# A change to a kernel

A Trainium2 kernel in raw Bass. Each change is traced through the code before it is run; then its result is given, and at the end why.

## The inputs

From the reference program:

~~~python
D_MODEL = 1024
BATCH = 1
SEQ = 1024
DEPTH = 1
DEC_BATCH = 8
DEC_SEQ = 8
PAST_LEN = 8192
PAGE_SIZE = 128
H_A = 4
DK_A = 128
DV_A = 128
CONV_A = 4
CHUNK_A = 64
H_B = 4
DH_B = 128
H_IDX = 8
D_IDX = 64
TOPK_MAX = 256
Q_BLOCK = 128
N_BUCKETS = 32
MAX_DIST = 2048
D_FF = 2816
CONV_F = 3
EPS = 1e-6
QKV_A = H_A * (2 * DK_A + DV_A)
IN_SIZES = (QKV_A, H_A, H_A, H_A * DV_A, 3 * H_B * DH_B, H_IDX * D_IDX, D_IDX, H_IDX, D_MODEL, D_MODEL)
IN_TOTAL = sum(IN_SIZES)
kernel_name = 'hybrid_deltanet_dsa_convffn_step'
_drawn_inputs = setup_inputs
def setup_inputs(seed: int = 0) -> dict:
    key = jax.random.key(seed)
    ks = jax.random.split(key, 32)
    f32 = jnp.float32
    n_pages = PAST_LEN // PAGE_SIZE
    n_used = DEC_BATCH * n_pages
    n_pool = n_used + n_used // 4
    def nrm(k, shape, scale):
        return jax.random.normal(k, shape, f32) * scale
    page_table = jax.random.permutation(ks[0], n_pool)[:n_used].reshape(DEC_BATCH, n_pages).astype(jnp.int32)
    dt = jnp.exp(jax.random.uniform(ks[13], (DEPTH, H_A), f32, math.log(1e-3), math.log(1e-1)))
    return {
        'x_prompt': nrm(ks[1], (BATCH, SEQ, D_MODEL), 1.0),
        'x_sample': nrm(ks[2], (DEC_BATCH, DEC_SEQ, D_MODEL), 1.0),
        'cache_k': nrm(ks[3], (DEPTH, n_pool, PAGE_SIZE, H_B, DH_B), 1.0),
        'cache_v': nrm(ks[4], (DEPTH, n_pool, PAGE_SIZE, H_B, DH_B), 1.0),
        'cache_idx_k': nrm(ks[5], (DEPTH, n_pool, PAGE_SIZE, D_IDX), 1.0),
        'state_a_conv': nrm(ks[6], (DEPTH, DEC_BATCH, CONV_A - 1, QKV_A), 1.0),
        'state_a_rec': nrm(ks[7], (DEPTH, DEC_BATCH, H_A, DK_A, DV_A), 0.1),
        'state_ffn_conv': nrm(ks[8], (DEPTH, DEC_BATCH, CONV_F - 1, 2 * D_FF), 1.0),
        'page_table': page_table,
        'w_in': nrm(ks[9], (DEPTH, D_MODEL, IN_TOTAL), D_MODEL ** -0.5),
        'conv_a_w': nrm(ks[10], (DEPTH, CONV_A, QKV_A), CONV_A ** -0.5),
        'a_log': jnp.log(jax.random.uniform(ks[11], (DEPTH, H_A), f32, 1.0, 16.0)),
        'dt_bias': dt + jnp.log(-jnp.expm1(-dt)),
        'norm_a_g': 1.0 + nrm(ks[12], (DEPTH, DV_A), 0.02),
        'w_proj_a': nrm(ks[14], (DEPTH, H_A * DV_A, D_MODEL), (H_A * DV_A) ** -0.5),
        'w_proj_b': nrm(ks[15], (DEPTH, H_B * DH_B, D_MODEL), (H_B * DH_B) ** -0.5),
        'w_out': nrm(ks[16], (DEPTH, D_MODEL, D_MODEL), D_MODEL ** -0.5),
        'rel_bias': nrm(ks[17], (N_BUCKETS, H_B), 0.5),
        'norm1_g': 1.0 + nrm(ks[18], (DEPTH, D_MODEL), 0.02),
        'norm2_g': 1.0 + nrm(ks[19], (DEPTH, D_MODEL), 0.02),
        'w_up': nrm(ks[20], (DEPTH, D_MODEL, 2 * D_FF), D_MODEL ** -0.5),
        'conv_f_w': nrm(ks[21], (DEPTH, CONV_F, 2 * D_FF), CONV_F ** -0.5),
        'conv_f_b': nrm(ks[22], (DEPTH, 2 * D_FF), 0.02),
        'w_down': nrm(ks[23], (DEPTH, D_FF, D_MODEL), D_FF ** -0.5),
        'final_g': 1.0 + nrm(ks[24], (D_MODEL,), 0.02),
    }
def setup_inputs(seed=0):
    import zlib
    import numpy as np
    out = dict(_drawn_inputs(seed))
    spreads = {}
    factors = {'norm_a_g': 8.0, 'norm2_g': 2.807, 'conv_f_b': 4.082, 'final_g': 8.119, 'rel_bias': 3.41}
    for name, (base, spread) in spreads.items():
        noise = np.random.default_rng([zlib.crc32(name.encode()), seed]).standard_normal(out[name].shape)
        drawn = base * np.exp(spread * noise) if base else spread * noise
        out[name] = __import__('jax').numpy.asarray(drawn.astype(out[name].dtype))
    for name, factor in factors.items():
        out[name] = (out[name] * factor).astype(out[name].dtype)
    return out
~~~

## The kernel

This version passes the check below. Parts that the changes do not touch are left out, as marked.

~~~python
from contextlib import ExitStack
import numpy as np
import concourse.bass as bass
from concourse import mybir
F32 = mybir.dt.float32
F32R = mybir.dt.float32r
BF16 = mybir.dt.bfloat16
I32 = mybir.dt.int32
U32 = mybir.dt.uint32
ALU = mybir.AluOpType
ACT = mybir.ActivationFunctionType
AX = mybir.AxisListType
P = 128
DM, SEQ, DEC_B, DEC_T = 1024, 1024, 8, 8
NS = DEC_B * DEC_T
T = SEQ + NS
KD = DM // P
H, DH = 4, 128
HI, DI = 8, 64
PAST, PAGE = 8192, 128
N_PAGES = PAST // PAGE
TOPK = 256
NT = SEQ // P
FF = 2816
FC = FF // P
EPS = 1e-6
N_BUCKETS, MAX_DIST = 32, 2048
CK_ROWS = 640 * PAGE
CI_ROWS = 640 * 8
ARENA = 53000
NEG, MARK = -1e30, -3e38
FAR = 1e6
TOKENS = [(0, 512), (512, 512), (1024, NS)]
A_CH = 3 * H
PR_Z, PR_Q, PR_K, PR_GA, PR_GB, PR_N = 12, 16, 20, 24, 32, 40
REV = SEQ + P
VEC = {}
def _vec_columns():
    at = 0
# ... lines 40 to 45 left out
CONSTS = ["IDN", "ONES", "UP", "UPS", "ST", "STS", "BLK", "CAU", "NEW", "L0", "L1", "L2", "L3", "L4", "L5", "L6",
          "THR", "BEQ", "IOT"]
C_AT = {n: i * P for i, n in enumerate(CONSTS)}
N_CONST = len(CONSTS) * P
# ... lines 50 to 70 left out
    for lev in range(7):
# ... lines 72 to 88 left out
    const = np.concatenate([np.asarray(c[n], np.float32) for n in CONSTS], axis=1)
# ... lines 90 to 97 left out
def program(nc, a, o, s):
    with ExitStack() as ctx:
        def sb(name, n, dt=F32, parts=P):
            return ctx.enter_context(nc.sbuf_tensor(name, [parts, n], dt))
        def lasting(name):
            return ctx.enter_context(nc.semaphore(name))
        phase = []
        def sem(name):
            phase.append(nc.alloc_semaphore(name))
            return phase[-1]
# ... lines 108 to 116 left out
        rest = early.enter_context(nc.sbuf_tensor("rest", [P, ARENA - BASE], F32))
        psum = ctx.enter_context(nc.psum_tensor("psum", [P, 4096], F32))
        def at(off, n, dt=F32):
            assert off + n <= BASE or off >= BASE, (off, n)
            v = base[:, off:off + n] if off < BASE else rest[:, off - BASE:off - BASE + n]
            return v if dt == F32 else v.bitcast(dt)
        PP = [psum[:, 0:1536], psum[:, 1536:3072]]
        BK = [psum[:, k * 512:(k + 1) * 512] for k in range(8)]
        top = [0]
        def take(n):
            top[0] += n
            return top[0] - n
        const = at(take(N_CONST), N_CONST)
        vec = at(take(N_VEC), N_VEC)
        def C(name, rows=P, cols=P):
            return const[0:rows, C_AT[name]:C_AT[name] + cols]
        def V(name, k=0, n=1):
            return vec[:, VEC[name] + k:VEC[name] + k + n]
        def column(k, rows=P):
            return const[0:rows, C_AT["THR"] + k:C_AT["THR"] + k + 1]
        eps, qpos, newat, parity = column(64), column(65, NS), column(66, NS), column(67)
# ... lines 138 to 144 left out
        idx_cache = at(take(P), P, I32)
        new_sel = at(take(DEC_T), DEC_T)
        dist_t = at(take(P), P)
        lgs = at(take(512), 512)
        work = top[0]
        assert work + KD * T == BASE
        XN = at(take(KD * T), KD * T).rearrange("p (k t) -> p k t", t=T)
# ... lines 152 to 155 left out
        WB = [at(w, 4096).rearrange("p (k n) -> p k n", n=512) for w in (wb, wb2)]
# ... lines 157 to 159 left out
        STG = [at(stg + b * T, T) for b in range(4)]
        VST = [at(take(512), 512) for b in range(2)]
        z = take(KD * T)
        X = at(z, KD * T).rearrange("p (k t) -> p k t", t=T)
# ... lines 164 to 191 left out
        KG = [at(z + 4096, 4096).rearrange("p (n d) -> p n d", d=512), at(kg2, 4096).rearrange("p (n d) -> p n d", d=512)]
        QBC = [at(pg + b * 2048, 2048) for b in range(2)]
        QKS = at(take(512), 512).rearrange("p (c t) -> p c t", t=NS)
        ISC = [at(take(8), 8, I32) for b in range(2)]
        PDM = at(take(4), 4)
        LG8 = at(take(32), 32)
        assert top[0] <= ARENA, top[0]
        own_a, own_v, own_g, s_const = lasting("own_act"), lasting("own_dve"), lasting("own_pool"), lasting("consts_in")
        s_wix, s_x = sem("idx_weights_in"), sems("x_in", 4)
        s_sq, s_sqmm, s_std, s_xn = sem("squares"), sem("squares_summed"), sem("deviation"), sem("normed")
        s_full, s_free = sems("pp_full", 2), sems("pp_free", 2)
# ... lines 203 to 205 left out
        s_pt, s_pix, s_pg = sem("page_table_in"), sem("page_rows"), sems("pages_in", 4)
        s_ktp, s_kte, s_dot, s_dotp = sem("kt_psum"), sems("kt_out", 2), sems("dots_done", 2), sems("dots_psum", 2)
        s_rle, s_cmb, s_sce = sems("relu_out", 2), sems("combined", 2), sem("scores_out")
        s_nk, s_nke = sem("new_scores_psum"), sem("new_scores_out")
        s_load, _, s_sto = sems("weights_in", 2), None, sems("stored", 4)
        s_vps, s_vst, s_vo = sem("v_psum"), sems("v_staged", 2), sems("v_stored", 2)
        s_qks, s_qkp, s_qke, s_qso = sem("qk_sample_in"), sem("qk_sample_psum"), sem("qk_sample_out"), sem("qk_sample_stored")
        s_ptr, s_lists, s_ltp, s_idx = sem("page_rows_in"), sem("lists"), sem("lists_psum"), sem("indices")
        s_lg, s_rpe, s_rpu = sem("prompt_dots"), sems("prompt_relu", 2), sems("prompt_relu_used", 2)
        s_kgi, s_kgm, s_kgu = sems("keys_in", 2), sems("keys_times_queries", 2), sems("keys_summed", 2)
# ... lines 216 to 224 stand in the diff
                self.eng, self.s, self.n = eng, s, n
# ... lines 226 to 229 left out
            def settle(self):
                self.eng.wait_ge(self.s, self.n)
        def gather_rows(pool, own, ring, cache, s_in, s_u, isc, pdm, beside=None, then=None):
            own(pool.memset(pdm, 0.0))
            for b in range(2):
                own(pool.memset(ring[b], 0.0))
            n0 = own.n
# ... lines 237 to 265 stand in the diff
        with nc.Block() as block:
            @block.sync
            def _(sp):
                for q in range(4):
                    sp.dma_start(X[:, 2 * q:2 * q + 2, :], a["X"][:, 2 * q:2 * q + 2, :]).then_inc(s_x[q], 16)
                sp.dma_start(WIX, a["WIX"]).then_inc(s_wix, 16)
                sp.dma_start(WSM, a["WSM"]).then_inc(s_wix, 16)
                sp.dma_start(WB[0], a["WG"][0]).then_inc(s_load[0], 16)
# ... lines 274 to 316 left out
            def _(pool):
# ... lines 318 to 320 left out
                for j in range(8):
                    for g in range(4):
# ... lines 323 to 325 left out
                        pool.indirect_dma_start(
                            out=PG[g].rearrange("p o n -> p (o n)"), out_offset=None, in_=a["CI"],
# ... lines 328 to 340 stand in the diff
                pe.wait_ge(s_const, 32)
                uses = [0, 0]
                def project(b, K, weights, rhs, used=None):
                    n = uses[b] if used is None else used
                    if used is not None or n:
                        pe.wait_ge(s_free[b], n)
# ... lines 347 to 362 left out
                for t in range(NT + 2):
                    t0, n = (t * P, P) if t < NT else (SEQ, NS) if t == NT else (T - P, P)
# ... lines 365 to 432 left out
                for b in range(2):
                    pe.wait_ge(s_vst[b], 5 - b)
# ... lines 435 to 450 stand in the diff
                        r = slice(DI * (h % 2), DI * (h % 2) + DI)
                        if u >= 2:
                            pe.wait_ge(s_rpe[u % 2], u // 2)
                        for k0 in range(0, L, 512):
                            n = min(512, L - k0)
                            last = pe.matmul(psum[:, 1024 * (u % 2) + k0:1024 * (u % 2) + k0 + n],
                                             QI[r, h // 2, i * P:(i + 1) * P], KI[r, k0:k0 + n], start=True, stop=True)
# ... lines 458 to 473 stand in the diff
                own = Own(act, own_a)
                act.dma_start(const, a["CONST"]).then_inc(s_const, 16)
                act.dma_start(vec, a["VEC"]).then_inc(s_const, 16)
                for k in range(KD):
# ... lines 478 to 480 left out
                    act.activation(STG[k % 2], X[:, k, :], ACT.Square).then_inc(s_sq, 1)
# ... lines 482 to 500 left out
                with act.Fori(0, N_A // 2) as i:
                    for b in range(2):
                        for c in range(4):
                            act.wait_ge(s_sto[c], i * 32 + 16 * b)
                            act.wait_ge(s_full[c % 2], i * 4 + (U0 + 2 * b + c // 2 + 1))
                            act.activation(STG[c], PP[c % 2][:, 0:T], ACT.Copy).then_inc(s_free[c % 2], 1)
# ... lines 507 to 512 left out
                for b in range(2):
# ... lines 514 to 520 stand in the diff
                        if u >= 2:
                            act.wait_ge(s_rpu[u % 2], u // 2)
                        act.wait_ge(s_lg, u + 1)
                        act.activation(RP[u % 2][:, 0:L], psum[:, 1024 * (u % 2):1024 * (u % 2) + L], ACT.Relu,
                                       scale=wabs[:, i, h:h + 1]).then_inc(s_rpe[u % 2], 1)
# ... lines 526 to 534 stand in the diff
                        act.wait_ge(s_kgm[b], kg // 2 + 1)
# ... lines 536 to 540 left out
                        last.then_inc(s_kgu[b], 1)
# ... lines 542 to 544 left out
            def _(dve):
# ... lines 546 to 614 left out
                n0 = own.n
# ... lines 616 to 633 left out
                own(dve.tensor_copy(L["BV"][lo, :], L["LV"][up, ::-1]))
# ... lines 635 to 641 left out
                own(dve.tensor_tensor(L["LT1"][lo, :], L["LI"][lo, :], L["BI"][lo, :], ALU.subtract))
# ... lines 643 to 645 left out
                own(dve.tensor_tensor(L["LT1"][lo, :], L["LT1"][lo, :], L["LA"][lo, :], ALU.mult))
# ... lines 647 to 649 left out
                own(dve.tensor_scalar(L["KNEW"][lo, :], L["KEY"][lo, :], float(PAST), None, ALU.is_ge))
                own(dve.tensor_copy(KINT[lo, :], L["KEY"][lo, :]))
# ... lines 652 to 657 stand in the diff
# ... lines 658 to 662 left out
                n0 = own.n
                with dve.Fori(0, N_PAGES // 2) as r:
                    own.n = r * 4 + n0
                    for k in range(2):
                        dve.wait_ge(own_v, r * 4 + (n0 - 1 + k))
                        own(dve.tensor_scalar(L["LT2" if k else "LT1"][lo, :], L["KPG"][lo, :], C("IOT", NS)[:, bass.ds(r * 2 + k, 1)],
# ... lines 669 to 677 stand in the diff
                own(dve.tensor_scalar(L["LT2"][lo, :], L["KEY"][lo, :], newat, float(-PAST), ALU.subtract, ALU.add))
                own.settle()
                own(dve.scalar_tensor_tensor(out=L["LT1"][lo, :], in0=L["KNEW"][lo, :], scalar=FAR, in1=L["LT1"][lo, :], op0=ALU.mult, op1=ALU.add))
                dve.tensor_scalar(L["LT3"][lo, :], L["LT3"][lo, :], qpos, None, ALU.add).then_inc(s_lists, 1)
                for k0 in (0, 4):
                    own(dve.tensor_tensor(EQ4, L["LT2"][lo, :].unsqueeze(1).to_broadcast([NS, 4, TOPK]),
                                          C("THR", NS)[:, N_BUCKETS + k0:N_BUCKETS + k0 + 4].unsqueeze(2).to_broadcast([NS, 4, TOPK]), ALU.is_equal))
# ... lines 685 to 692 left out
                for i in range(2, NT):
# ... lines 694 to 705 left out
                    D = WK[i % 2][:, P * i:P * (i + 1)]
# ... lines 707 to 710 left out
                    n0 = own.n
# ... lines 712 to 714 left out
                        own(dve.tensor_scalar(DMY[:, 2 * k:2 * k + 2], C("ONES")[:, 0:2], 1.0, None, ALU.mult))
# ... lines 716 to 722 left out
                    own.n = n0 + TOPK
                    own.settle()
                    for k, (m8, W) in enumerate(pair):
# ... lines 726 to 742 stand in the diff
        OB = at(work + H * T, H * T).rearrange("p (h t) -> p h t", t=T)
        top[0] = work + 2 * H * T
        work2 = top[0]
        QKV = at(take(A_CH * T), A_CH * T).rearrange("p (c t) -> p c t", t=T)
# ... lines 747 to 752 stand in the diff
        CI = [at(take(CW), CW) for _ in range(3)]
        CV = [at(take(SEQ), SEQ) for _ in range(3)]
# ... lines 755 to 761 stand in the diff
# ... lines 762 to 766 left out
        BUFS = ["KC", "VC", "R", "D", "GM", "ATT", "BM", "BL0", "BL1", "TI", "UI", "YS", "KBG", "KDC", "VB", "NW", "QD", "VN"]
        TILE = [{n: take(HD) for n in BUFS} for _ in range(2)]
        TILE.append(TILE[0])
# ... lines 770 to 781 stand in the diff
        s_gexp, s_gabs, s_gate, s_s0 = sem("decay_rate"), sem("gate_abs"), sem("gates"), sem("sample_state_in")
# ... lines 783 to 796 left out
        def await_stage(eng, x, who, stage, i=0):
# ... lines 798 to 820 left out
        s_rec, s_z, s_zs = sem("states_stored"), sems("z_in", 2), sems("z_silu", 2)
        s_osq, s_onp, s_one = sems("out_squares", 2), sems("out_norm_psum", 2), sems("out_norm", 2)
        s_on = sems("out_normed", 2)
        with nc.Block() as block:
            @block.sync
            def _(sp):
                sp.dma_start(SIN, s["PR"][0:A_CH, :, SEQ:T].rearrange("c p t -> p c t")).then_inc(s_si, 16)
                sp.dma_start(SAS, a["SA"]).then_inc(s_si, 16)
                with sp.Fori(0, 4) as i:
                    for b in range(3):
                        chunk = bass.ds(i * 2 + b, 1) if b < 2 else bass.ds(i + 8, 1)
                        sp.wait_ge(s_cv[b], i)
                        sp.dma_start(CI[b][:, 3:CW], s["PR"][chunk, :, :].rearrange("o p n -> p (o n)")).then_inc(s_ci[b], 16)
# ... lines 834 to 842 left out
# ... lines 843 to 849 stand in the diff
                own = Own(pool, own_g, counts["pool"])
# ... lines 851 to 859 left out
                with pool.Fori(0, NT // 2) as i:
# ... lines 861 to 863 left out
                    for x in range(2):
# ... lines 865 to 869 left out
# ... lines 870 to 880 stand in the diff
                with pe.Fori(0, 4) as i:
# ... lines 882 to 1050 left out
                for h in range(H):
                    b = h % 2
                    pe.wait_ge(s_osq[b], h // 2 + 1)
# ... lines 1054 to 1060 stand in the diff
                own = Own(act, own_a, counts["act"])
                act.activation(EXPA, V("alog", 0, H), ACT.Exp).then_inc(s_gexp, 1)
# ... lines 1063 to 1066 left out
                act.activation(GT1, GT1, ACT.Ln, bias=C("ONES")[:, 0:1]).then_inc(s_gexp, 1)
                counts["act"] = own.n
                act.wait_ge(s_cvs, 1)
                act.activation(QKV[:, :, SEQ:T], CVS.rearrange("p c b t -> p c (b t)"), ACT.Silu).then_inc(s_cvsa, 1)
# ... lines 1071 to 1155 left out
                for h in range(H):
# ... lines 1157 to 1171 stand in the diff
                own(dve.tensor_tensor(G, smw[:, 0:NT + 1, 12:16], V("dtb", 0, H).unsqueeze(1).to_broadcast([P, NT + 1, H]), ALU.add))
# ... lines 1173 to 1180 left out
                own(dve.tensor_tensor(G, G, GT1, ALU.add))
# ... lines 1182 to 1187 stand in the diff
                own.settle()
                own(dve.tensor_copy(COAS[:, :, 3:27].rearrange("p c (b t) -> p c b t", t=3), CIS[:, :, :, 8:11]))
                taps = V("wa", 0, 4 * A_CH).rearrange("p (c j) -> p c j", j=4)
# ... lines 1191 to 1203 left out
                n0 = own.n
# ... lines 1205 to 1275 left out
                def values(x, i):
                    n, mat, tok, feat, bank, pm, pt, pf = shapes(x)
                    await_stage(dve, x, "pe", "vt", i)
                    done(x, "dve", dve.tensor_tensor(tok["VB"], pt[3], over_dims(SMALL[x]["GB"][0:n, H:2 * H], n), ALU.mult))
                def doubling(x, i, lev):
                    n, mat, tok, feat, bank, pm, pt, pf = shapes(x)
                    await_stage(dve, x, "pe", f"tu{lev}", i)
                    if lev < LEV[x]:
                        done(x, "dve", dve.tensor_tensor(mat["TI"], mat["TI"], pm[1], ALU.subtract))
                    done(x, "dve", dve.tensor_tensor(mat["UI"], mat["UI"], pm[2], ALU.subtract))
# ... lines 1286 to 1319 left out
                first_inverse(x, 0)
# ... lines 1321 to 1328 stand in the diff
                        if b >= 2:
                            dve.wait_ge(s_sps, b - 1)
                        dve.tensor_scalar(KDM[b % 2][0:NS, :], at(TILE[x]["KDC"], HD)[0:NS, :], C("BEQ", NS)[:, b:b + 1], None,
# ... lines 1332 to 1336 left out
                        dve.tensor_tensor(S0[:, k, :, :], S0[:, k, :, :], BK[4 + k % 2].rearrange("p (h e) -> p h e", h=H), ALU.add).then_inc(s_sns, 1)
# ... lines 1338 to 1347 stand in the diff
        end_phase()
        top[0] = work2
        QF = at(take(H * T), H * T).rearrange("p (h t) -> p h t", h=H)
        KF = at(take(H * T), H * T).rearrange("p (h t) -> p h t", h=H)
# ... lines 1352 to 1359 stand in the diff
# ... lines 1360 to 1365 left out
        SRW = TOPK + DEC_T
# ... lines 1367 to 1373 stand in the diff
        BNR = at(take(H * DEC_T), H * DEC_T)[lo, :].rearrange("p (h t) -> p h t", h=H)
        DQ = at(take(DEC_T), DEC_T)[lo, :]
# ... lines 1376 to 1390 stand in the diff
                sp.dma_start(HOT[0:N_BUCKETS, :], a["HOT"]).then_inc(s_rel, 16)
# ... lines 1392 to 1406 stand in the diff
            @block.gpsimd
# ... lines 1408 to 1412 left out
            def _(pe):
# ... lines 1414 to 1422 left out
                pe.wait_ge(s_toc, H)
# ... lines 1424 to 1430 stand in the diff
                        last = pe.transpose(psum[0:NS, 2048 + h * TOPK + f * P:2048 + h * TOPK + (f + 1) * P], by_head[:, f, h, :], ident)
                last.then_inc(s_srp, 1)
                pe.wait_ge(s_sp, 1)
# ... lines 1434 to 1492 left out
            def _(act):
# ... lines 1494 to 1505 left out
                for u in range(NU + 2):
# ... lines 1507 to 1512 left out
                    if 1 <= u <= NU:
# ... lines 1514 to 1518 left out
                        act.activation(PTB[v % 2].rearrange("p k n -> p (k n)")[:, 0:L], psum[:, 2048:2048 + L], ACT.Copy).then_inc(s_tc, 1)
# ... lines 1520 to 1523 left out
                        act.activation(OB[:, h, i * P:(i + 1) * P], BK[6][:, 0:P], ACT.Copy).then_inc(s_oc, 1)
# ... lines 1525 to 1554 stand in the diff
                                      blk.unsqueeze(1).to_broadcast([NS, H, DEC_B, DEC_T]), ALU.mult))
                own(dve.tensor_scalar(DQ, C("THR", NS)[:, N_BUCKETS:N_BUCKETS + DEC_T], -1.0, qpos, ALU.mult, ALU.add))
# ... lines 1557 to 1577 left out
                dve.tensor_tensor(SR, SR, SM4[:, 0:H].unsqueeze(2).to_broadcast([NS, H, SRW]), ALU.subtract).then_inc(s_sx, 1)
                dve.wait_ge(s_se, 1)
# ... lines 1580 to 1583 left out
                own(dve.tensor_tensor(SR, SR, SM4[:, H:2 * H].unsqueeze(2).to_broadcast([NS, H, SRW]), ALU.mult))
# ... lines 1585 to 1591 stand in the diff
                    own(dve.reciprocal(RS[:, 2 * b + 1:2 * b + 2], RS[:, 2 * b:2 * b + 1]))
                    own.settle()
                    dve.tensor_scalar(LG[b][:, 0:L], LG[b][:, 0:L], RS[:, 2 * b + 1:2 * b + 2], None, ALU.mult).then_inc(s_pn, 1)
                dve.wait_ge(s_bt, 48)
# ... lines 1596 to 1634 left out
            def take(self, n):
                self.at += n
                assert self.at <= self.n, (self.at, self.n)
                return self.all[:, self.at - n:self.at]
# ... lines 1639 to 1645 left out
        with ExitStack() as stage:
# ... lines 1647 to 1656 left out
            with nc.Block() as block:
# ... lines 1658 to 1676 left out
                def _(pe):
                    uses = [0, 0]
# ... lines 1679 to 1881 left out
                            dve.tensor_scalar(STEP[:, 0:4], C("ONES")[:, 0:4], 1.0, None, ALU.mult).then_inc(own_v, 1)
# ... lines 1883 to 2042 left out
    const, comb, onehot = shape_constants()
# ... lines 2044 to 2104 left out
~~~

## The check

Each version is built for the chip and then run in the instruction-level simulator with its race detector on. The run must end, and the outputs must be finite and agree with the reference within bounds. A version can fail by a data race, a semaphore race, a deadlock, NaN or inf, wrong values, a read of memory that it has not written, or a refusal by the build. The simulator fills memory that was never written with NaN and refuses most reads of bytes that still belong to an earlier tile. The race detector takes semaphore waits and drains, with what follows from them, as order. Queue order serves between TensorE's matmuls and transposes, except in the row-tile case below; on another engine it does not order a compute instruction's write after an earlier compute instruction's read, whatever the distance. It also counts as data races, when nothing orders them, two engines on one PSUM bank and 32-partition quadrant, reads included; two matmuls from different row tiles of one tiling mode into one bank and quadrant; and two Pool instructions in which different Q7 cores both read or both write the same 16 partitions, the cores being counted from each operand's start partition. A wait on an engine's compute instruction covers its earlier compute instructions. Most reads of SBUF or PSUM bytes last written under another tensor's name are refused, padding included.

## Change 1, to the kernel above

~~~diff
--- before.py
+++ after.py
@@ -216,9 +216,9 @@
         s_qbc = sems("queries_in", 2)
         N_A = 6
         s_gp, s_gat = sem("gates_psum"), sem("gates_out")
-        K_POOL = 8
-        BESIDE = {3: "gkgg", 5: "kgkggkg", 7: "kgkgkgkgggggg"}
-        assert "".join(BESIDE.values()).count("g") == 16 and "".join(BESIDE.values()).count("k") == K_POOL
+        GATES_FIRST = 4
+        BESIDE = {3: "kgkg", 5: "kgkgkgkgkk", 7: "kgkgkgkgkkggkk"}
+        assert "".join(BESIDE.values()).count("g") == 16 - GATES_FIRST and "".join(BESIDE.values()).count("k") == 16
         U0 = 3
         class Own:
             def __init__(self, eng, s, n=0):
@@ -237,29 +237,22 @@
             def carry(k):
                 pool.wait_ge(own_g, i * 6 + (n0 + k))
                 pool.tensor_tensor(pdm[:, 2:4], pdm[:, 0:2], pdm[:, 0:2], ALU.add).then_inc(own_g, 1)
-            for first, last in ((0, K_POOL // 2), (K_POOL // 2, 8)):
-                with pool.Fori(first, last) as i:
+            with pool.Fori(0, 8) as i:
+                for b in range(2):
+                    pool.wait_ge(s_u[b], i)
+                    carry(3 * b)
+                    pool.tensor_copy(isc[b], idx_cache[:, bass.ds(i * 16 + 8 * b, 8)]).then_inc(own_g, 1)
+                    carry(3 * b + 2)
+                    if beside:
+                        beside(i, b)
+                    for n in range(8):
+                        pool.indirect_dma_start(out=ring[b][:, n, :], out_offset=None, in_=a[cache],
+                                                in_offset=bass.IndirectOffsetOnAxis(ap=isc[b][:, n:n + 1], axis=0),
+                                                bounds_check=CK_ROWS - 1, oob_is_err=False).then_inc(s_in[b], 16)
+                if then:
                     for b in range(2):
-                        pool.wait_ge(s_u[b], i)
-                        carry(3 * b)
-                        pool.tensor_copy(isc[b], idx_cache[:, bass.ds(i * 16 + 8 * b, 8)]).then_inc(own_g, 1)
-                        carry(3 * b + 2)
-                        if beside:
-                            beside(i, b)
-                        for n in range(8):
-                            pool.indirect_dma_start(out=ring[b][:, n, :], out_offset=None, in_=a[cache],
-                                                    in_offset=bass.IndirectOffsetOnAxis(ap=isc[b][:, n:n + 1], axis=0),
-                                                    bounds_check=CK_ROWS - 1, oob_is_err=False).then_inc(s_in[b], 16)
-                    if then and first == 0:
-                        for b in range(2):
-                            then(i, b)
+                        then(i, b)
             own.n = n0 + 48
-        def times_queries(eng, i, b):
-            eng.wait_ge(s_qbc[b], i * 16 + 16)
-            eng.wait_ge(s_kgi[b], i * P + P)
-            kv = KG[b].rearrange("p (q f) d -> p q f d", f=2)
-            eng.tensor_tensor(kv, kv, QBC[b].rearrange("p (q d) -> p q d", d=512).unsqueeze(2)
-                              .to_broadcast([P, 4, 2, 512]), ALU.mult).then_inc(s_kgm[b], 1)
         def alone(eng):
             eng.wait_ge(s_const, 32)
         counts = {}
@@ -328,13 +321,17 @@
                             in_offset=bass.IndirectOffsetOnAxis(ap=PIX[:, n:n + 1], axis=0),
                             bounds_check=CI_ROWS - 1, oob_is_err=False).then_inc(s_pg[g], 16)
                 pool.wait_ge(s_idx, 1)
-                def multiply(i, b):
-                    times_queries(pool, i, b)
+                def times_queries(i, b):
+                    pool.wait_ge(s_qbc[b], i * 16 + 16)
+                    pool.wait_ge(s_kgi[b], i * P + P)
+                    kv = KG[b].rearrange("p (q f) d -> p q f d", f=2)
+                    pool.tensor_tensor(kv, kv, QBC[b].rearrange("p (q d) -> p q d", d=512).unsqueeze(2)
+                                       .to_broadcast([P, 4, 2, 512]), ALU.mult).then_inc(s_kgm[b], 1)
                 def load_queries(i, b):
                     pool.dma_start(QBC[b], s["QS"][bass.ds(i * 8 + 4 * b, 4), :].rearrange("q n -> (q n)")
                                    .partition_broadcast(P)).then_inc(s_qbc[b], 16)
                 pool.wait_ge(s_qso, 32)
-                gather_rows(pool, own, KG, "CK", s_kgi, s_kgu, ISC, PDM, load_queries, multiply)
+                gather_rows(pool, own, KG, "CK", s_kgi, s_kgu, ISC, PDM, load_queries, times_queries)
                 counts["pool"] = own.n
             @block.tensor
             def _(pe):
@@ -435,16 +432,30 @@
                     for h in range(H):
                         last = pe.transpose(BK[6 + b][0:NS, h * P:(h + 1) * P], QKS[:, 4 * b + h, :], ident)
                     last.then_inc(s_qkp, 1)
+                def gate_chunk(g):
+                    w, c = (g // 4 + 1) % 2, g % 4
+                    if c == 0:
+                        pe.wait_ge(s_load[w], 16 * (g // 8) + (64 if w else 80))
+                    if g:
+                        pe.wait_ge(s_gat, g)
+                    for k in range(KD):
+                        for t0, n in TOKENS:
+                            last = pe.matmul(psum[:, 2048 + t0:2048 + t0 + n], WB[w][:, k, c * P:(c + 1) * P], XN[:, k, t0:t0 + n],
+                                             start=(k == 0), stop=(k == KD - 1))
+                    last.then_inc(s_gp, 1)
+                pe.wait_ge(s_qke, 2)
+                for b in range(2):
+                    pe.wait_ge(s_free[b], uses[b])
+                for g in range(GATES_FIRST):
+                    gate_chunk(g)
+                pe.wait_ge(s_gat, GATES_FIRST)
                 pe.wait_ge(s_lists, 1)
-                pe.wait_ge(s_qke, 2)
                 for n, name in enumerate(("LT1", "LT3")):
                     for hh in range(2):
                         last = pe.transpose(BK[6][:, (2 * n + hh) * NS:(2 * n + hh + 1) * NS],
                                             LST[name][0:NS, hh * P:(hh + 1) * P], ident[0:NS, 0:NS])
                 last.then_inc(s_ltp, 1)
-                for b in range(2):
-                    pe.wait_ge(s_free[b], uses[b])
-                u = g = 0
+                u, g = 0, GATES_FIRST
                 for i in range(2, NT):
                     L = P * (i + 1)
                     for h in range(HI):
@@ -458,16 +469,7 @@
                         last.then_inc(s_lg, 1)
                         u += 1
                     for _ in range(BESIDE.get(i, "").count("g")):
-                        w, c = (g // 4 + 1) % 2, g % 4
-                        if c == 0:
-                            pe.wait_ge(s_load[w], 16 * (g // 8) + (64 if w else 80))
-                        if g:
-                            pe.wait_ge(s_gat, g)
-                        for k in range(KD):
-                            for t0, n in TOKENS:
-                                last = pe.matmul(psum[:, 2048 + t0:2048 + t0 + n], WB[w][:, k, c * P:(c + 1) * P], XN[:, k, t0:t0 + n],
-                                                 start=(k == 0), stop=(k == KD - 1))
-                        last.then_inc(s_gp, 1)
+                        gate_chunk(g)
                         g += 1
             @block.scalar
             def _(act):
@@ -514,7 +516,13 @@
                     act.wait_ge(s_vo[b], 16 * (5 - b))
                     act.wait_ge(s_qkp, b + 1)
                     act.activation(VST[b][0:NS, :], BK[6 + b][0:NS, :], ACT.Copy).then_inc(s_qke, 1)
-                u = g = kg = 0
+                def gate_out(g):
+                    act.wait_ge(s_sto[g % 4], 16 * (N_A + g // 4))
+                    act.wait_ge(s_gp, g + 1)
+                    act.activation(STG[g % 4], psum[:, 2048:2048 + T], ACT.Sigmoid).then_inc(s_gat, 1)
+                for g in range(GATES_FIRST):
+                    gate_out(g)
+                u, g, kg = 0, GATES_FIRST, 0
                 for i in range(2, NT):
                     L = P * (i + 1)
                     for h in range(HI):
@@ -526,9 +534,7 @@
                         u += 1
                     for what in BESIDE.get(i, ""):
                         if what == "g":
-                            act.wait_ge(s_sto[g % 4], 16 * (N_A + g // 4))
-                            act.wait_ge(s_gp, g + 1)
-                            act.activation(STG[g % 4], psum[:, 2048:2048 + T], ACT.Sigmoid).then_inc(s_gat, 1)
+                            gate_out(g)
                             g += 1
                             continue
                         b = kg % 2
@@ -652,6 +658,7 @@
                 dve.wait_ge(s_ptr, 16)
                 own(dve.tensor_copy(PTR[lo, :], PTRI[lo, :]))
                 own(dve.memset(L["ACC"][lo, :], 0.0))
+                own(dve.memset(L["BV"][lo, :], 0.0))
                 own.settle()
                 kpi, koi = L["LA"][lo, :].bitcast(I32), L["LB"][lo, :].bitcast(I32)
                 own(dve.tensor_scalar(kpi, KINT[lo, :], 7, None, ALU.arith_shift_right))
@@ -669,9 +676,12 @@
                                               PTR[lo, bass.ds(r * 2 + k, 1)], ALU.is_equal, ALU.mult))
                     own.n = r * 4 + (n0 + 1)
                     for k in range(2):
-                        dve.wait_ge(own_v, r * 4 + (n0 + (2, 3)[k]))
-                        dve.tensor_tensor(L["ACC"][lo, :], L["ACC"][lo, :], L["LT2" if k else "LT1"][lo, :], ALU.add).then_inc(own_v, 1)
+                        dve.wait_ge(own_v, r * 4 + (n0 + 1 + k))
+                        acc = L["BV" if k else "ACC"][lo, :]
+                        dve.tensor_tensor(acc, acc, L["LT2" if k else "LT1"][lo, :], ALU.add).then_inc(own_v, 1)
                 own.n = n0 + 2 * N_PAGES
+                own.settle()
+                own(dve.tensor_tensor(L["ACC"][lo, :], L["ACC"][lo, :], L["BV"][lo, :], ALU.add))
                 own.settle()
                 own(dve.scalar_tensor_tensor(out=L["LT1"][lo, :], in0=L["ACC"][lo, :], scalar=float(PAGE), in1=L["KOF"][lo, :], op0=ALU.mult, op1=ALU.add))
                 own(dve.scalar_tensor_tensor(out=L["LT3"][lo, :], in0=L["KNEW"][lo, :], scalar=-100.0, in1=L["KEY"][lo, :], op0=ALU.mult, op1=ALU.subtract))
@@ -726,17 +736,10 @@
                         t = i - 1 + k
                         own(dve.tensor_scalar(mask[:, mask_at[t]:mask_at[t] + P * (t + 1)], W, 0.5 * MARK, NEG, ALU.is_gt, ALU.mult))
                     own.settle()
-                for g in range(K_POOL, 16):
-                    b = g % 2
-                    times_queries(dve, g // 2, b)
-                    dve.wait_ge(s_kgm[b], g // 2 + 1)
-                    for f in range(2):
-                        last = dve.tensor_reduce(lgs[:, f * TOPK + 4 * H * g:f * TOPK + 4 * H * (g + 1)].rearrange("p (q h) -> p q h", h=H),
-                                                 KG[b].rearrange("p (q f) (h d) -> p q f h d", f=2, h=H)[:, :, f, :, :], AX.X, ALU.add)
-                    last.then_inc(s_kgu[b], 1)
                 counts["dve"] = own.n
         end_phase()
         HD = H * DH
+        ASCALE = DH ** -0.5
         CW = T + 3
         NSC = DEC_B * (DEC_T + 3)
         OA = at(work, H * T).rearrange("p (h t) -> p h t", t=T)
@@ -747,6 +750,7 @@
         S0 = at(take(DEC_B * HD), DEC_B * HD).rearrange("p (b h e) -> p b h e", b=DEC_B, h=H)
         GATES = at(take(2 * (NT + 1) * H), 2 * (NT + 1) * H).rearrange("p (k t h) -> p k t h", k=2, h=H)
         G, BETA = GATES[:, 0, :, :], GATES[:, 1, :, :]
+        BKT, MNG, SBI = [at(work + H * T + c, n) for c, n in ((0, P), (P, P), (2 * P, HD))]
         GT1 = at(take((NT + 1) * H), (NT + 1) * H).rearrange("p (t h) -> p t h", h=H)
         EXPA = at(take(H), H)
         z2 = top[0]
@@ -755,7 +759,6 @@
         SQ = [at(take(T), T) for _ in range(2)]
         NR = [at(take(T), T) for _ in range(2)]
         RT = [at(take(T), T) for _ in range(2)]
-        RN = [c[:, 0:T] for c in CI]
         SIN = at(take(A_CH * NS), A_CH * NS).rearrange("p (c t) -> p c t", t=NS)
         SAS = at(take(A_CH * 3 * DEC_B), A_CH * 3 * DEC_B).rearrange("p (c t) -> p c t", t=3 * DEC_B)
         CIS = at(take(A_CH * NSC), A_CH * NSC).rearrange("p (c b t) -> p c b t", c=A_CH, b=DEC_B)
@@ -770,12 +773,18 @@
         SMALL = [{n: at(take(8), 8) for n in ("GB", "GC", "EX", "GD", "BG")} for _ in range(2)]
         SMALL.append(SMALL[0])
         ST = [at(take(HD), HD) for _ in range(2)]
+        OSQ, OZ, ORT, ORN = [[at(TILE[0]["KC"] + (2 * n + b) * T, T) for b in range(2)] for n in range(4)]
+        assert 8 * T <= len(BUFS) * HD
+        EQ = at(TILE[1]["KC"], N_BUCKETS * P).rearrange("p (m n) -> p m n", m=N_BUCKETS)
+        EQR = at(TILE[1]["KC"] + N_BUCKETS * P, N_BUCKETS * P).rearrange("p (m n) -> p m n", m=N_BUCKETS)
+        assert 2 * N_BUCKETS * P <= len(BUFS) * HD
         GBJ = at(take(DEC_B * H), DEC_B * H)
         ELS = at(take(DEC_B * H), DEC_B * H)
         KDM = [at(take(HD), HD) for _ in range(2)]
         assert top[0] <= ARENA, top[0]
         s_ci, s_cv, s_cva = sems("conv_in", 3), sems("conv_done", 3), sems("conv_silu", 3)
         s_si, s_cvs, s_cvsa, s_coa = sem("sample_conv_in"), sem("sample_conv"), sem("sample_silu"), sem("conv_state_stored")
+        s_bkt, s_eq, s_eqr, s_eqd = sem("buckets"), sem("buckets_one_hot"), sem("buckets_biased"), sem("bias_summed")
         s_qkn = sems("qk_normed", 2)
         s_nrt, s_ort = sems("norm_root", 2), sems("out_norm_root", 2)
         s_sqa, s_nmp, s_nme = sems("conv_squares", 2), sems("norm_psum", 2), sems("norm_out", 2)
@@ -843,7 +852,7 @@
                 for h in range(H):
                     if h >= 2:
                         sp.wait_ge(s_on[h % 2], h // 2)
-                    sp.dma_start(NR[h % 2], s["PR"][PR_Z + h]).then_inc(s_z[h % 2], 16)
+                    sp.dma_start(OZ[h % 2], s["PR"][PR_Z + h]).then_inc(s_z[h % 2], 16)
                 sp.wait_ge(s_rec, 32)
             @block.gpsimd
             def _(pool):
@@ -870,11 +879,21 @@
                         done(x, "pool", pool.tensor_tensor(decayed, state, over_dims(SMALL[x]["EX"][:, 4:8], P), ALU.mult))
                 for lev in range(LEV[2] + 1):
                     blocks_of_level(2, lev, 0)
+                pool.wait_ge(s_eq, 1)
+                def biased(h):
+                    if h:
+                        pool.wait_ge(s_eqd, h)
+                    pool.tensor_tensor(EQR, EQ, V("rb", h * N_BUCKETS, N_BUCKETS).unsqueeze(2).to_broadcast([P, N_BUCKETS, P]),
+                                       ALU.mult).then_inc(s_eqr, 1)
+                biased(0)
+                biased(1)
                 pool.wait_ge(s_els, 1)
                 await_stage(pool, 2, "pe", "o")
                 for b in range(DEC_B):
                     ins = pool.tensor_tensor(S0[:, b, :, :], S0[:, b, :, :], over_dims(ELS[:, H * b:H * b + H], P), ALU.mult)
                     ins.then_inc(s_s0d, 1)
+                biased(2)
+                biased(3)
                 counts["pool"] = own.n
             @block.tensor
             def _(pe):
@@ -1054,7 +1073,7 @@
                     if h >= 2:
                         pe.wait_ge(s_ort[b], h // 2)
                     for t0, n in TOKENS:
-                        last = pe.matmul(PP[b][:, t0:t0 + n], C("ONES"), SQ[b][:, t0:t0 + n], start=True, stop=True)
+                        last = pe.matmul(PP[b][:, t0:t0 + n], C("ONES"), OSQ[b][:, t0:t0 + n], start=True, stop=True)
                     last.then_inc(s_onp[b], 1)
             @block.scalar
             def _(act):
@@ -1157,15 +1176,15 @@
                     b = h % 2
                     if h >= 2:
                         act.wait_ge(s_onp[b], h // 2)
-                    act.activation(SQ[b], OA[:, h, :], ACT.Square).then_inc(s_osq[b], 1)
+                    act.activation(OSQ[b], OA[:, h, :], ACT.Square).then_inc(s_osq[b], 1)
                     act.wait_ge(s_z[b], 16 * (h // 2 + 1))
-                    act.activation(NR[b], NR[b], ACT.Silu).then_inc(s_zs[b], 1)
+                    act.activation(OZ[b], OZ[b], ACT.Silu).then_inc(s_zs[b], 1)
                     if h >= 2:
                         act.wait_ge(s_on[b], h // 2)
                     act.wait_ge(s_onp[b], h // 2 + 1)
-                    act.activation(RT[b], PP[b][:, 0:T], ACT.Ln, scale=1.0 / DH, bias=eps).then_inc(s_ort[b], 1)
+                    act.activation(ORT[b], PP[b][:, 0:T], ACT.Ln, scale=1.0 / DH, bias=eps).then_inc(s_ort[b], 1)
                     act.wait_ge(s_ort[b], h // 2 + 1)
-                    act.activation(RN[b], RT[b], ACT.Exp, scale=-0.5).then_inc(s_one[b], 1)
+                    act.activation(ORN[b], ORT[b], ACT.Exp, scale=-0.5).then_inc(s_one[b], 1)
             @block.vector
             def _(dve):
                 own = Own(dve, own_v, counts["dve"])
@@ -1182,6 +1201,14 @@
                 own.settle()
                 own(dve.scalar_tensor_tensor(out=G, in0=G, scalar=-1.0, in1=EXPA.unsqueeze(1).to_broadcast([P, NT + 1, H]),
                                              op0=ALU.mult, op1=ALU.mult))
+                own(dve.memset(BKT, 0.0))
+                n0 = own.n
+                with dve.Fori(0, N_BUCKETS - 1) as m:
+                    dve.wait_ge(own_v, m + n0)
+                    dve.scalar_tensor_tensor(out=BKT, in0=dist_t, scalar=const[:, bass.ds(m + C_AT["THR"], 1)], in1=BKT,
+                                             op0=ALU.is_ge, op1=ALU.add).then_inc(own_v, 1)
+                own.n = n0 + N_BUCKETS - 1
+                dve.tensor_scalar(MNG, dist_t, 0.0, NEG, ALU.is_lt, ALU.mult).then_inc(s_bkt, 1)
                 dve.wait_ge(s_si, 32)
                 own(dve.tensor_copy(CIS.rearrange("p c b t -> p (c b) t")[:, :, 3:11], SIN.rearrange("p c (b t) -> p (c b) t", t=DEC_T)))
                 own(dve.tensor_copy(CIS.rearrange("p c b t -> p (c b) t")[:, :, 0:3], SAS.rearrange("p c (b t) -> p (c b) t", t=3)))
@@ -1321,8 +1348,17 @@
                 attention(x, 0, QKV[:, 0:H, SEQ:T])
                 keys(x, 0)
                 values(x, 0)
-                for lev in (1, 2):
-                    doubling(x, 0, lev)
+                dve.wait_ge(s_bkt, 1)
+                dve.tensor_tensor(EQ, BKT.unsqueeze(1).to_broadcast([P, N_BUCKETS, P]),
+                                  C("THR")[:, N_BUCKETS:2 * N_BUCKETS].unsqueeze(2).to_broadcast([P, N_BUCKETS, P]), ALU.is_equal).then_inc(s_eq, 1)
+                def sum_bias(h):
+                    dve.wait_ge(s_eqr, h + 1)
+                    dve.tensor_reduce(SBI.rearrange("p (h n) -> p h n", h=H)[:, h, :], EQR.rearrange("p m n -> p n m"), AX.X,
+                                      ALU.add).then_inc(s_eqd, 1)
+                doubling(x, 0, 1)
+                doubling(x, 0, 2)
+                sum_bias(0)
+                sum_bias(1)
                 await_stage(dve, x, "dve", "kd")
                 for b in range(DEC_B + 2):
                     if b < DEC_B:
@@ -1338,10 +1374,17 @@
                 for h in range(H):
                     b = h % 2
                     dve.wait_ge(s_zs[b], h // 2 + 1)
-                    own(dve.scalar_tensor_tensor(out=OA[:, h, :], in0=OA[:, h, :], scalar=V("gn"), in1=NR[b], op0=ALU.mult, op1=ALU.mult))
+                    own(dve.scalar_tensor_tensor(out=OA[:, h, :], in0=OA[:, h, :], scalar=V("gn"), in1=OZ[b], op0=ALU.mult, op1=ALU.mult))
                     dve.wait_ge(s_one[b], h // 2 + 1)
                     own.settle()
-                    dve.tensor_tensor(OA[:, h, :], OA[:, h, :], RN[b], ALU.mult).then_inc(s_on[b], 1)
+                    dve.tensor_tensor(OA[:, h, :], OA[:, h, :], ORN[b], ALU.mult).then_inc(s_on[b], 1)
+                    if h in (0, 1):
+                        sum_bias(h + 2)
+                dve.wait_ge(s_eqd, H)
+                lgv = lgs.rearrange("p (n h) -> p n h", h=H)
+                own(dve.scalar_tensor_tensor(out=lgv, in0=lgv, scalar=ASCALE, in1=SBI.rearrange("p (h n) -> p n h", h=H), op0=ALU.mult, op1=ALU.add))
+                own.settle()
+                own(dve.tensor_tensor(lgv, lgv, MNG.unsqueeze(2).to_broadcast([P, P, H]), ALU.add))
                 for b in range(2):
                     dve.wait_ge(s_on[b], 2)
                 counts["dve"] = own.n
@@ -1352,8 +1395,6 @@
         bias_at, v_at = take(H * SEQ), take(NT * HD)
         BIAS = at(bias_at, H * SEQ).rearrange("p (h j) -> p h j", h=H)
         VT = at(v_at, NT * HD).rearrange("p (t n) -> p t n", n=HD)
-        EQ = at(bias_at, N_BUCKETS * P).rearrange("p (m n) -> p m n", m=N_BUCKETS)
-        EQR = at(v_at, N_BUCKETS * P).rearrange("p (m n) -> p m n", m=N_BUCKETS)
         VSN = at(take(HD), HD)
         VG = [at(take(4096), 4096).rearrange("p (n d) -> p n d", d=HD) for _ in range(2)]
         ISC2 = [at(take(8), 8, I32) for _ in range(2)]
@@ -1367,7 +1408,6 @@
         SR = at(take(H * SRW), H * SRW)[0:NS, :].rearrange("p (h k) -> p h k", h=H)
         TOES, HOT = LG[0:2], LG[2]
         RELB = at(take(H), H)
-        BKT, MNG, SBI = at(take(P), P), at(take(P), P), at(take(HD), HD)
         lo = slice(0, NS)
         NX = at(take(H * NS), H * NS)[lo, :].rearrange("p (h b t) -> p h b t", h=H, b=DEC_B)
         BN = at(take(H * 64), H * 64)[lo, :].rearrange("p (h t m) -> p h t m", h=H, t=DEC_T)
@@ -1376,15 +1416,14 @@
         SM4 = at(take(8), 8)[lo, :]
         assert top[0] <= ARENA, top[0]
         s_rel, s_qkf, s_toep, s_toc, s_toe = sem("bias_rows_in"), sem("q_k_in"), sem("bias_psum"), sem("bias_row"), sems("bias_row_stored", 2)
-        s_bd, s_bt, s_kps, s_nd = sem("sample_bias"), sem("bias_and_values_in"), sem("k_stored"), sem("new_dots")
-        s_lg2, s_srp, s_sx, s_se, s_sp = sem("sample_logits"), sem("sample_rows"), sem("sample_shifted"), sem("sample_exp"), sem("sample_probs")
+        s_bt, s_kps, s_nd = sem("bias_and_values_in"), sem("k_stored"), sem("new_dots")
+        s_srp, s_sx, s_se, s_sp = sem("sample_rows"), sem("sample_shifted"), sem("sample_exp"), sem("sample_probs")
         s_ptp, s_pt2, s_nv, s_nvc = sem("sample_probs_psum"), sem("sample_probs_by_key"), sem("new_values"), sem("new_values_out")
         s_vgi, s_vgu = sems("values_in", 2), sems("values_used", 2)
         s_lgp, s_lgr, s_mx, s_ex, s_pn = sem("logits_psum"), sem("logits_read"), sem("maximum"), sem("exp_done"), sem("probs")
         s_tp, s_tc, s_ov, s_oc = sem("probs_transposed"), sem("probs_by_key"), sem("out_psum"), sem("out_copied")
         STEPS = [(i, h) for i in range(NT) for h in range(H)]
         NU = len(STEPS)
-        ASCALE = DH ** -0.5
         with nc.Block() as block:
             @block.sync
             def _(sp):
@@ -1392,15 +1431,14 @@
                 sp.dma_start(RELB[0:N_BUCKETS, :], a["RELB"]).then_inc(s_rel, 16)
                 sp.dma_start(QF, s["PR"][PR_Q:PR_Q + H].rearrange("c p t -> p c t")).then_inc(s_qkf, 16)
                 sp.dma_start(KF, s["PR"][PR_K:PR_K + H].rearrange("c p t -> p c t")).then_inc(s_qkf, 16)
+                sp.dma_start(VT, o["VP"].rearrange("(t p) n -> p t n", p=P)).then_inc(s_bt, 16)
+                sp.dma_start(VSN[0:NS, :], o["VS"]).then_inc(s_bt, 16)
                 for h in range(H):
                     sp.wait_ge(s_toc, h + 1)
                     sp.dma_start(s["TOE"][h], TOES[h % 2]).then_inc(s_toe[h % 2], 16)
                 for b in range(2):
                     sp.wait_ge(s_toe[b], 16 * H // 2)
-                sp.wait_ge(s_bd, 1)
                 sp.dma_start(BIAS, bass.AP(s["TOE"].tensor, P - 1, [[REV - 1, P], [P * REV, H], [1, SEQ]])).then_inc(s_bt, 16)
-                sp.dma_start(VT, o["VP"].rearrange("(t p) n -> p t n", p=P)).then_inc(s_bt, 16)
-                sp.dma_start(VSN[0:NS, :], o["VS"]).then_inc(s_bt, 16)
                 sp.wait_ge(s_qkf, 32)
                 sp.dma_start(o["KP"].rearrange("h p t -> p h t"), KF[:, :, 0:SEQ]).then_inc(s_kps, 16)
                 sp.wait_ge(s_kps, 16)
@@ -1424,7 +1462,6 @@
                 for h in range(H):
                     last = pe.matmul(BK[3][0:NS, h * NS:(h + 1) * NS], QF[:, h, SEQ:T], KF[:, h, SEQ:T], start=True, stop=True)
                 last.then_inc(s_nd, 1)
-                pe.wait_ge(s_lg2, 1)
                 by_head = lgs.rearrange("p (f q h) -> p f h q", f=2, h=H)
                 for h in range(H):
                     for f in range(2):
@@ -1525,30 +1562,6 @@
             @block.vector
             def _(dve):
                 own = Own(dve, own_v, counts["dve"])
-                own(dve.memset(BKT, 0.0))
-                n0 = own.n
-                with dve.Fori(0, N_BUCKETS - 1) as m:
-                    dve.wait_ge(own_v, m + n0)
-                    dve.scalar_tensor_tensor(out=BKT, in0=dist_t, scalar=const[:, bass.ds(m + C_AT["THR"], 1)], in1=BKT,
-                                             op0=ALU.is_ge, op1=ALU.add).then_inc(own_v, 1)
-                own.n = n0 + N_BUCKETS - 1
-                own.settle()
-                buckets = C("THR")[:, N_BUCKETS:2 * N_BUCKETS]
-                own(dve.tensor_tensor(EQ, BKT.unsqueeze(1).to_broadcast([P, N_BUCKETS, P]),
-                                      buckets.unsqueeze(2).to_broadcast([P, N_BUCKETS, P]), ALU.is_equal))
-                own(dve.tensor_scalar(MNG, dist_t, 0.0, NEG, ALU.is_lt, ALU.mult))
-                own.settle()
-                for h in range(H):
-                    rb = V("rb", h * N_BUCKETS, N_BUCKETS).unsqueeze(2).to_broadcast([P, N_BUCKETS, P])
-                    own(dve.tensor_tensor(EQR, EQ, rb, ALU.mult))
-                    own.settle()
-                    own(dve.tensor_reduce(SBI.rearrange("p (h n) -> p h n", h=H)[:, h, :], EQR.rearrange("p m n -> p n m"), AX.X, ALU.add))
-                    own.settle()
-                lgv = lgs.rearrange("p (n h) -> p n h", h=H)
-                own(dve.scalar_tensor_tensor(out=lgv, in0=lgv, scalar=ASCALE, in1=SBI.rearrange("p (h n) -> p n h", h=H), op0=ALU.mult, op1=ALU.add))
-                own.settle()
-                dve.tensor_tensor(lgv, lgv, MNG.unsqueeze(2).to_broadcast([P, P, H]), ALU.add).then_inc(s_lg2, 1)
-                dve.wait_ge(s_lg2, 1)
                 dve.wait_ge(s_nd, 1)
                 blk = C("BLK", NS, NS).rearrange("p (b t) -> p b t", b=DEC_B)
                 own(dve.tensor_tensor(NX, BK[3][lo, 0:H * NS].rearrange("p (h b t) -> p h b t", h=H, b=DEC_B),
@@ -1585,7 +1598,6 @@
                 own.settle()
                 dve.tensor_tensor(NX, SR[:, :, TOPK:SRW].unsqueeze(2).to_broadcast([NS, H, DEC_B, DEC_T]),
                                   blk.unsqueeze(1).to_broadcast([NS, H, DEC_B, DEC_T]), ALU.mult).then_inc(s_sp, 1)
-                dve.tensor_copy(DQ, DQ).then_inc(s_bd, 1)
                 def normalise(u):
                     L, b = P * (STEPS[u][0] + 1), u % 3
                     dve.wait_ge(s_ex, u + 1)
~~~

### Trace

1. Hunks in order.
 - BESIDE is rewritten and GATES_FIRST = 4 added.
 - `gather_rows` becomes one Fori, with the multiply in every trip.
 - `times_queries` becomes Pool only.
 - PE: `gate_chunk`, four gates before the `s_lists` wait (banks 4 to 6).
 - ACT: `gate_out`, four first.
 - DVE page loop: second accumulator `BV`.
 - The DVE multiply/reduce tail is removed.
 - Phase 2: BKT, MNG, SBI lie in OB's range, EQ/EQR in TILE[1], OSQ/OZ/ORT/ORN in TILE[0], RN is gone, and semaphores `s_bkt, s_eq, s_eqr, s_eqd` are new.
 - SP, PE, ACT: output norm buffers renamed. Pool: `biased`. DVE: buckets, `sum_bias`, final `lgv`.
 - Phase 3: the bias code, `s_bd` and `s_lg2` are removed, and the VT and VSN loads move earlier.

2. Counts. "kgkg" has 2 k and 2 g. "kgkgkgkgkk" has 6 k and 4 g. "kgkgkgkgkkggkk" has 8 k and 6 g. That makes k = 16 and g = 12 = 16 - 4, so both asserts hold.

3. Gather loop. A trip adds 6 to `own_g` (two carries and a copy per b). `carry(0)` at i=0 waits n0; i=4 waits n0+24; at i=7 `carry(5)` waits n0+47; the end is n0+48. Can a gather overwrite KG before it is consumed? `pool.wait_ge(s_u[b], i)` needs the i-th ACT reduction on b, and ACT waited `s_kgm[b] >= kg // 2 + 1`, so both the multiply and the reduction are over. The same wait protects QBC before `load_queries`. ISC is rewritten only after the multiply's wait on `s_kgi[b] >= i*128+128`, so its gathers have landed.

4. A cycle between ACT and Pool? At tile 3 ACT takes kg 0 and 1, which need Pool trip 0, which needs `s_idx`. That chain comes through `s_lists` and `s_ltp`, ahead of DVE's top-k loop. Trip 1 needs `s_kgu >= 1`, given by kg 0 and 1. The last pair, kg 14 and 15, needs trip 7, which needs `s_kgu >= 7` from kg 12 and 13. No cycle appears.

5. Early gates on PE. psum[2048:3136] is banks 4, 5 and the start of 6. `s_qke >= 2` means that ACT has read BK[6] and BK[7]; `s_free[b] >= uses[b]` releases PP[1] (banks 3 to 5). Next, `pe.transpose(BK[6]...)` for the lists follows `pe.wait_ge(s_gat, GATES_FIRST)`, so ACT has left bank 6. Chunk 4 writes bank 6 after tile 3: by then PE waited `s_rpe`, ACT waited `s_rpu`, and those DVE uses stand after the list section. DVE's PSUM reads inside the list section are in left-out lines, and nothing printed puts one in banks 4 or 5.

6. Early gates on ACT. `s_sto[g % 4] >= 96` for g 0 to 3 asks only for the six earlier stores; g=4 asks 112, the store of gate 0. PE waits `s_load[1] >= 64`, as chunk 0 did before. SP's order is left out, but no printed line makes these loads depend on `s_lists`.

7. Page loop. In trip r, LT1 and LT2 are counts 4r+n0+1 and +2. The ACC add waits 4r+n0+1 and the BV add waits 4r+n0+2: each sees its own product. In trip r+1 the LT1 write waits n0+4r+3, the ACC add that read LT1; the LT2 write waits n0+4r+4, the BV add. The sums' own recurrence is covered too. At r=31 the end is n0+128. Then settle, ACC += BV, settle. BV is zeroed before the printed settle. Its last merge use precedes the LT1 multiply; the settles between are mostly unseen. The total over pages is the same one-hot sum, exact in fp32.

8. BKT, MNG, SBI. They span 768 floats from work+H*T, inside OB's 4352 and below BASE. OB is written only in phase 3 in printed code. The memset is count n0; the loop waits n0+m for m=0..30. `s_bkt` sits on the MNG write, a later DVE instruction, so waiting on it covers the bucket chain.

9. EQ and EQR take 8192 of TILE[1]'s 9216 floats. May another engine still use tile x=1? DVE writes EQ after `values(x, 0)`, which awaits PE's "vt" of x=2. PE issues that after the prompt loop, so the wait covers all PE work on x=1, and through its waits the producers on ACT, Pool and DVE. x=2 itself lives in TILE[0]. Pool touches EQR only after `s_eq`.

10. Bias handshake. Pool: all x=2 blocks, `biased(0)`, then `biased(1)` on `s_eqd >= 1`. DVE reaches `sum_bias(0)` after doubling 2, whose blocks Pool issued before; EQ was posted before doubling 1. No loop. `biased(2)` needs 2, already posted; `sum_bias(2)` at h=0 needs `s_eqr >= 3`; `biased(3)` needs 3; `sum_bias(3)` at h=1 needs 4. Every EQR rewrite follows its reduction. Pool's operands are SBUF and start at partition 0, so the cores keep their partitions.

11. Output norm buffers. 8T = 8704 <= 9216. OSQ covers KC, VC, R, D and some GM; ACT writes it after PE's output for x=2, which depended on the DVE stages reading those. ORN covers KDC, still read in DVE's KDM loop; ACT writes ORN after `s_onp[b]`, whose PE matmuls stand after the state matmuls that consumed KDM. OZ is a DMA target: for h 0 and 1 no wait is printed, and SP's earlier lines are left out. The closing `sp.wait_ge(s_rec, 32)` has no state store printed after the z loop, which suggests that the stores and their waits come first. This stays the least visible guard.

12. `lgv`. `dve.wait_ge(s_eqd, H)` covers SBI; a settle lies between scale/add and mask; MNG is covered by `s_bkt`. The lgs columns were filled by ACT in phase 1. The phase boundary orders the last write before PE's transposes, now that `s_lg2` is gone. The formula and ASCALE are those removed from phase 3.

13. Phase 3. Removed `s_bd` protected BIAS and VT while they held EQ and EQR; those moved. `s_bt` still totals 48, which DVE waits in full. The transposes go to banks 4 and 5 after `s_toc >= H`; DVE reads bank 3. No conflict.

14. Weighing. No printed line gives a fault. The riskiest new access is DVE's EQ write over TILE[1], closed by the await of PE "vt" in `values(x, 0)`; next is the z load into OZ, resting on unseen SP lines. The forecast is a pass, with a data race as the main alternative.

Verdict before the run: it passes the check (chance of passing: 77 in 100).

### Result

The version passed the check.

## Why change 1 passed

A near version failed with a data race:

~~~text
RaceCondition: Single-core race (core 0)
WRITE(rest) without proper synchronization with prior op READ(rest) which is Pool instruction #334, but this WRITE is only synchronized with Pool instructions through #333. The current op is SDMA packets on HWDGE queue of SP (qSPDynamicHW) engines 0,1,2,3,4,5,6,7,8,9,10,11,12,13,14,15 (#90 on engine 0).
Prior Instruction I-3394 :  PL TensorTensor wait:S[bias_summed]>=2 out=[dt.float32@rest_set+30576:[[37999, 128], [1, 4096]]] in=[dt.float32@rest_set+26480:[[37999, 128], [1, 4096]], dt.float32@base_set+2753:[[15001, 128], [1, 32], [0, 128]]] op=AluOpType.mult  update:S[buckets_biased]++1
[cut]
~~~

From that version to this one (the hunks that bear on the fault; 4 others are left out):

~~~diff
--- before.py
+++ after.py
@@ -775,4 +774,6 @@
         SMALL.append(SMALL[0])
         ST = [at(take(HD), HD) for _ in range(2)]
+        OSQ, OZ, ORT, ORN = [[at(TILE[0]["KC"] + (2 * n + b) * T, T) for b in range(2)] for n in range(4)]
+        assert 8 * T <= len(BUFS) * HD
         EQ = at(TILE[1]["KC"], N_BUCKETS * P).rearrange("p (m n) -> p m n", m=N_BUCKETS)
         EQR = at(TILE[1]["KC"] + N_BUCKETS * P, N_BUCKETS * P).rearrange("p (m n) -> p m n", m=N_BUCKETS)
@@ -852,5 +853,5 @@
                     if h >= 2:
                         sp.wait_ge(s_on[h % 2], h // 2)
-                    sp.dma_start(NR[h % 2], s["PR"][PR_Z + h]).then_inc(s_z[h % 2], 16)
+                    sp.dma_start(OZ[h % 2], s["PR"][PR_Z + h]).then_inc(s_z[h % 2], 16)
                 sp.wait_ge(s_rec, 32)
             @block.gpsimd
~~~

The riskiest access is the z load. SP issues it for heads 0 and 1 with no printed wait of its own, and for head 2 after `s_on[0]` only, while Pool may still be in `biased(2)`, reading EQ. The line that keeps it right is `OSQ, OZ, ORT, ORN = [[at(TILE[0]["KC"] + ...`, with `assert 8 * T <= len(BUFS) * HD`: 8704 of TILE[0]'s 9216 floats, so OZ ends before EQ at `TILE[1]["KC"]`.

In the near version the load went to `NR[h % 2]`. The message names Pool's multiply that waits `bias_summed>=2`, with EQ at rest+26480 as input, and a later write by SP's DMA queue, ordered only through Pool #333. The message does not name the head; likely it is 0, 1 or 2. Head 3's load waits `s_on[1]`, which DVE posts after `sum_bias(2)` has waited for `biased(2)`. That NR overlaps EQ follows from the message; the lines that reset `top[0]` are left out.

The rule, from the message: a DMA write over bytes that Pool reads needs an order after that very instruction. In the original kernel EQ was built in the next phase, beyond `end_phase()`, so NR could share those bytes.

On a chip. No chip run of this version is shown, and a pass in the simulator leaves that open.

The trace in hindsight. The forecast was right. Steps 9 to 11 decided it: they place EQ and EQR in TILE[1], keep the four pairs at 8704 of 9216 floats in TILE[0], and order each EQR rewrite after its reduction. Step 11 asked only about TILE[0]'s earlier users and never set the z load against Pool's reads of EQ; step 14 ranked EQ's first write higher. Steps 5, 6, 7 and 11 leaned on left-out lines: DVE's PSUM reads, SP's load order, the settles before `BV` is zeroed, and SP's waits before the z loop. For the checker, the pass settles these doubts.

To carry over. When scratch moves into an earlier phase and outlives its old owners there, compare its byte range with every DMA destination of that phase, and for each overlap whose DMA can come after the scratch's first write find a wait that covers the scratch's last reader on its own engine.
